# A change to a kernel

A Trainium2 kernel in raw Bass. Each change is traced through the code before it is run; then its result is given, and at the end why.

## The inputs

From the reference program:

~~~python
D_MODEL = 1024
BATCH = 1
SEQ = 512
DEPTH = 2
HEAD_DIM = 64
N_Q_HEADS = 8
N_KV_HEADS = 2
GQA_GROUP = N_Q_HEADS // N_KV_HEADS
WINDOW = 128
ROPE_THETA = 10000.0
RET_HEADS = 4
RET_QK_DIM = 128
RET_V_DIM = 2 * RET_QK_DIM
RET_CHUNK = 128
RET_THETA = 10000.0
D_FF = 4 * D_MODEL
EPS = 1e-6
ATT_Q = N_Q_HEADS * HEAD_DIM
ATT_KV = N_KV_HEADS * HEAD_DIM
RET_QK = RET_HEADS * RET_QK_DIM
RET_V = RET_HEADS * RET_V_DIM
SPLIT_SIZES = (ATT_Q, ATT_KV, ATT_KV, RET_QK, RET_QK, RET_V, RET_V, D_MODEL, D_MODEL)
W_IN = sum(SPLIT_SIZES)
SPLIT_POINTS = tuple(int(v) for v in np.cumsum(SPLIT_SIZES)[:-1])
CHUNK = 64
Q_BLOCK = 128
ATT_HEADS = 8
ATT_HEAD_DIM = 64
IDX_HEADS = 8
IDX_DIM = 64
TOPK_MAX = 256
ROPE_THETA_2 = 500000.0
ROPE_FRACTION_DIV = 4
GLA_HEADS = 4
GLA_DK = 128
GLA_DV = 256
GLA_GATE_RANK = 16
GLA_TAU = 16.0
D_FF_2 = 2816
CONV_WIDTH = 3
LN_EPS = 1e-5
DN_ALPHA = (2.0 * DEPTH) ** 0.25
DN_BETA = (8.0 * DEPTH) ** -0.25
IDXQ_WIDTH = IDX_HEADS * IDX_DIM
def setup_inputs(seed=0):
    out = dict(first_inputs(seed))
    for name, value in second_inputs(seed + 1).items():
        if name != "x":
            out[name + "_2"] = value
    return out
def setup_inputs(seed=0):
    import zlib
    import numpy as np
    out = dict(_drawn_inputs(seed))
    spreads = {}
    factors = {'sinks': 6.766,
     'gla_b_gate_2': 4.4,
     'gla_norm_g_2': 8.0,
     'b_mix_out_2': 2.699,
     'conv_b_2': 6.002}
    for name, (base, spread) in spreads.items():
        noise = np.random.default_rng([zlib.crc32(name.encode()), seed]).standard_normal(out[name].shape)
        drawn = base * np.exp(spread * noise) if base else spread * noise
        out[name] = __import__('jax').numpy.asarray(drawn.astype(out[name].dtype))
    for name, factor in factors.items():
        out[name] = (out[name] * factor).astype(out[name].dtype)
    return out
~~~

## The kernel

This version passes the check below. Parts that the changes do not touch are left out, as marked.

~~~python
from contextlib import ExitStack
import numpy as np
import concourse.bass as bass
from concourse import mybir
F32 = mybir.dt.float32
F32R = mybir.dt.float32r
I32 = mybir.dt.int32
ALU = mybir.AluOpType
ACT = mybir.ActivationFunctionType
AX = mybir.AxisListType.X
P = 128
D = 1024
S = 512
DEPTH = 2
KD = D // P
NB = S // P
EPS = 1e-6
LN_EPS = 1e-5
# ... lines 19 to 21 left out
HD = 64
WINDOW = 128
RET_HEADS, RET_QK, RET_V = 4, 128, 256
# ... lines 25 to 84 left out
VB = dict(gla_g=0, b_mix=8, ln1_g=16, ln1_b=24, ln2_g=32, ln2_b=40, conv_b=48, conv_w=92, g_final=224)
# ... lines 86 to 103 left out
CW = 1796
def _swap(pairs):
    m = np.zeros((P, P), np.float32)
    for to, of in pairs:
        m[of, to] = 1.0
    return m
def _constants():
# ... lines 111 to 119 left out
    scale = RET_QK ** -0.5
# ... lines 121 to 146 left out
class Steps:
    def __init__(self, eng, name, sem, marks, sems):
        self.eng, self.name, self.sem, self.marks, self.sems = eng, name, sem, marks, sems
        self.n = 0
    def after(self, *names, own=True):
        need = {}
        for name in names:
            if name is None or (name not in self.marks and not self.marks.get("complete")):
                continue
            who, n = self.marks[name]
            need[who] = max(need.get(who, 0), n)
        if own:
            need[self.name] = self.n
        for who, n in need.items():
            if n > 0:
                self.eng.wait_ge(self.sems[who], n)
    def done(self, instruction, *name):
        instruction.then_inc(self.sem, 1)
        self.n += 1
        if name:
            self.marks[name if len(name) > 1 else name[0]] = (self.name, self.n)
def program(nc, stream, x_in, consts_in, rot_in, vec_in, wgate_in, pos_in, out, marks):
    ctx = ExitStack()
    with ctx:
# ... lines 171 to 174 left out
        X = sb("x", [P, KD, S])
# ... lines 176 to 182 left out
        TMP = sb("tmp", [P, 4, S])
        CT = sb("ct", [P, CW])
        ROT = sb("rotary", [P, 2, S])
        VEC = sb("vec", [P, 2, VW])
        ST = sb("stats", [P, 108])
        WG = sb("w_gate", [32, S])
        PS = ctx.enter_context(nc.psum_tensor("ps", [P, 8, S], F32))
        raw_full = [sem("raw_full0"), sem("raw_full1")]
        hi_ready, lo_ready = sem("hi_ready"), sem("lo_ready")
        const_loaded, stored = sem("const_loaded"), sem("stored")
# ... lines 193 to 205 left out
        def const_dma(eng, dst, src, name):
            if n_consts[0]:
                eng.wait_ge(const_loaded, 16 * n_consts[0])
            eng.dma_start(dst, src).then_inc(const_loaded, 16)
# ... lines 210 to 212 left out
        def _(sp):
            for c in range(4):
                k = slice(2 * c, 2 * c + 2)
                sp.dma_start(X[:, k, :], x_in.rearrange("(k p) s -> p k s", p=P)[:, k, :]).then_inc(x_loaded[c], 16)
# ... lines 217 to 223 left out
            for k in range(KD):
                sp.wait_ge(sems["act"], marks.get(("b", DEPTH - 1, "ln2_x", k), ("act", 1))[1])
                sp.dma_start(out.rearrange("(k p) s -> p k s", p=P)[:, k, :], X[:, k, :]).then_inc(stored, 16)
            sp.wait_ge(stored, 16 * KD)
        @block.gpsimd
        def _(pool):
# ... lines 230 to 253 left out
        def pairs_a(l):
            out = []
            for i in range(16):
                n, j = i // 4, i % 4
                k0, nk = max(n - 1, 0), min(n + 1, 2)
                out.append(dict(nk=nk * P, q=AR[:, j, n * P:(n + 1) * P], k=AR[:, 4, k0 * P:(k0 + nk) * P],
                                v=lambda kb, k0=k0: AR[:, 5, (k0 + kb) * P:(k0 + kb + 1) * P],
                                mask=CT[:, 1796 - nk * P:1796], weight=1.0, sink=2 * j,
                                ready=[("a", l, "v_read"), ("a", l, "roped", 4)],
                                o=AR[:, 14 + j, n * P:(n + 1) * P]))
            return out
        def pairs_b(l):
            out = []
            for i in range(16):
                b, j = i // 4, i % 4
                out.append(dict(nk=(b + 1) * P, q=AR[:, j, b * P:(b + 1) * P], k=AR[:, 4 + j, 0:(b + 1) * P],
                                v=lambda kb, j=j: AR[:, 14 + kb, 2 * j * 64:(2 * j + 2) * 64],
                                mask=mask_b(b), weight=-NEG, sink=None,
                                ready=[("b", l, "mask", b)] + [("read", "b", l, "av", p, m) for p in range(2) for m in range(2)],
# ... lines 273 to 295 left out
        def _(pe):
            T = Steps(pe, "pe", sems["pe"], marks, sems)
# ... lines 298 to 301 left out
            def next_bank(name):
                b = tile[0] % ring[0]
                tile[0] += 1
                marks[("bank",) + name] = b
# ... lines 306 to 310 left out
            def gemm_tiles(n, kt, ms, xh, xl, ready, name):
                s = n % 2
                pe.wait_ge(lo_ready, n + 3)
                for m in range(ms):
                    b = next_bank(name(m))
                    T.after(bank_reader[b], own=False)
                    for k in range(kt):
                        if m == 0:
                            T.after(ready(k), own=False)
# ... lines 320 to 324 left out
                    if m == ms - 1:
                        marks[("panel", n)] = marks[name(m)]
                    yield
            def gemm(*args):
                for _ in gemm_tiles(*args):
                    pass
            def gemm_first(n, kt, ms, xh, xl, ready, name):
# ... lines 332 to 334 left out
                for b in banks:
                    T.after(bank_reader[b], own=False)
                for k in range(kt):
                    T.after(ready(k), own=False)
# ... lines 339 to 345 left out
                marks[("panel", n)] = marks[name(ms - 1)]
            def gemm_tok(*args):
                for _ in tok_tiles(*args):
                    pass
            def tok_tiles(n, ready, name):
                s = n % 2
                pe.wait_ge(lo_ready, n + 3)
                for t in range(NB):
                    if t % 2 == 0:
                        b = next_bank(name(t // 2))
                        T.after(bank_reader[b], own=False)
                    for k in range(KD):
                        if t == 0:
                            T.after(ready(k), own=False)
# ... lines 360 to 365 left out
                    if t % 2:
                        T.done(mm, *name(t // 2))
                        bank_reader[b] = ("read",) + name(t // 2)
                        if t == NB - 1:
                            marks[("panel", n)] = marks[name(1)]
                        yield
            def tok_pair(n, name, ready, t, l):
                for p in range(2):
                    yield from tok_tiles(n + p, ready, lambda m: (t, l, name, p, m))
            def column_sums(src, kt, bank, ready, after, name):
                T.after(*after, own=False)
                for k in range(kt):
                    T.after(ready(k), own=False)
                    mm = pe.matmul(PS[:, bank, :], CT[:, 128:256], src(k), start=(k == 0), stop=(k == kt - 1))
                    T.done(mm, *name, k)
                marks[name] = marks[name + (kt - 1,)]
            def token_sums(acc, bank, ready, name):
                T.after(ready, bank_reader[bank], own=False)
# ... lines 384 to 406 stand in the diff
            def attention(pairs, l, t, fillers, steps):
                ring[0] = 2
                def scores(i):
                    U, nk = pairs[i], pairs[i]["nk"]
                    for v in range(2):
                        h = slice(64 * v, 64 * v + 64)
                        T.after(*U["ready"], (t, l, "s_read", i - 1) if i else bank_reader[4 + v], own=False)
                        mm = pe.matmul(PS[:, 4 + v, 0:nk], U["q"][h], U["k"][h], start=True, stop=True)
                    T.done(mm, t, l, "s", i)
                def transposes(i):
                    nk = pairs[i]["nk"]
                    T.after((t, l, "p", i), *[(t, l, "pt_read", i - 1)] if i else bank_reader[6:8], own=False)
                    for v in range(2):
                        for c in range(0, nk, P):
                            mm = pe.transpose(PS[:, 6 + v, c:c + P], probs(i, nk)[:, v, c:c + P], CT[:, 0:128])
                    T.done(mm, t, l, "pt", i)
                def outputs(i):
                    U, n = pairs[i], pairs[i]["nk"] // P
                    T.after((t, l, "pt_read", i), (t, l, "o_read", i - 1) if i else bank_reader[2], own=False)
# ... lines 426 to 437 left out
                for _ in fillers:
# ... lines 439 to 446 left out
            def mixer_gemms(l, w, t, gates):
                for _ in gates:
                    pass
                for p in range(4):
                    (gemm if p else gemm_first)(w["wb"] + p, KD, 2, YH, YL, lambda k: (t, l, "r_lo", k), lambda m: (t, l, "wb", 2 * p + m))
                for p in range(4):
                    (gemm if p else gemm_first)(w["wo"] + p, KD, 2, XH, XL, lambda k: (t, l, "merged_lo", k),
# ... lines 454 to 460 stand in the diff
                    slot = (up_panel(ff, s if isinstance(g, int) else s + 2, per)) % 2
                    for p in range(2):
                        pe.wait_ge(lo_ready, n + p + 3)
                        if isinstance(g, int) and g == 0 and p == 0:
                            if l or t == "b":
                                pe.wait_ge(up_read, base_t)
                            for k in range(KD):
                                T.after(h_ready(k), own=False)
# ... lines 469 to 485 left out
                def down(g, s):
# ... lines 487 to 490 left out
                    for p in range(kt * 8 // 16):
                        pe.wait_ge(lo_ready, n + p + 3)
                        for m in range(ms):
                            d = p * ms + m
                            pe.wait_ge(down_added, CREDIT + base_d + 8 * g + d - 3)
                            for k in range(kt):
                                c = (k * ms + m) * P
                                sl = (slot + p) % 2
                                mm = split_products(PS[:, 4 + d % 4, :], k, k == kt - 1, WH[:, sl, c:c + P],
                                                    WL[:, sl, c:c + P], YH[:, kt * (s % 2) + k, :],
# ... lines 501 to 506 stand in the diff
                    down(2 * i, 0)
                    up(2 * i + 2, 2)
                    down(2 * i + 1, 1)
                for g in range(2 * trips, groups):
                    if g + 1 < groups:
                        up(g + 1, g + 1)
                    down(g, g)
# ... lines 514 to 516 left out
                marks[(t, l, "ffn_out")] = ("down_added", done)
                for k in range(KD):
                    marks[(t, l, "ffn_out", k)] = ("down_added", done - KD + 1 + k)
                end = ff + per * groups
                marks[("panel", end - 1)] = ("down_full", done)
                marks[("panel", end - 2)] = ("down_full", done - (4 if kt == 4 else 8))
            for l in range(DEPTH):
                w, t = at_a(l), "a"
                if l == 0:
                    T.after("ident_ones", own=False)
# ... lines 527 to 529 left out
                def swap_a(j):
                    swapped(AR[:, j, :], CT[:, 256:384], 4 + j % 2,
# ... lines 532 to 535 left out
                T.after("consts_a", own=False)
# ... lines 537 to 540 left out
                T.after(("read", t, l, "q", 5), bank_reader[6], own=False)
                for n in range(NB):
                    mm = pe.transpose(PS[:, 6, n * P:(n + 1) * P], AR[:, 18, n * P:(n + 1) * P], CT[:, 0:128])
# ... lines 544 to 546 left out
                for _ in retention_tiles(0):
# ... lines 548 to 556 left out
                def retention_swaps():
                    for j in range(8):
                        swapped(AR[:, 6 + j, :], CT[:, 384:512], 3,
# ... lines 560 to 576 left out
                def retention_squares(h):
                    column_sums(lambda e: AR[:, 2 + e, :], 2, 3, lambda e: (t, l, "r_sq", h, e),
                                [(t, l, "r_ms_read", h - 1) if h else bank_reader[3]], (t, l, "r_ms", h))
                fill = fillers()
                for h in range(RET_HEADS):
                    q, k, v = AR[:, 6 + h, :], AR[:, 10 + h, :], AR[:, 14 + 2 * (h % 2):16 + 2 * (h % 2), :].rearrange("p a (b e) -> p (a b) e", b=2)
                    run(fill)
                    T.after((t, l, "r_out_read", h - 1) if h else (t, l, "s_read", 15), own=False)
                    for c in range(NB):
# ... lines 586 to 588 left out
                    for c in range(NB):
                        mm = pe.transpose(PS[:, 5, c * P:(c + 1) * P], k[:, c * P:(c + 1) * P], CT[:, 0:128])
# ... lines 591 to 594 left out
                    T.after((t, l, "kz", h), ("read", t, l, "rv", h, 0), ("read", t, l, "rv", h, 1),
                            (t, l, "state", h - 1, 3) if h else (t, l, "pt_read", 15), own=False)
                    for c in range(NB - 1):
                        mm = pe.matmul(PS[:, 6 + c // 2, (c % 2) * 256:(c % 2) * 256 + 256], TMP[:, 1, c * P:(c + 1) * P],
# ... lines 599 to 622 left out
            for l in range(DEPTH):
# ... lines 624 to 643 left out
                for i in range(12):
                    b, j, bank = 1 + i // 4, i % 4, 4 + 2 * (i % 2)
                    T.after((t, l, "dots_read", i - 2) if i >= 2 else (t, l, "roped", 12), (t, l, "iw_read"),
                            bank_reader[7], own=False)
                    for v in range(2):
                        h = slice(64 * v, 64 * v + 64)
                        mm = pe.matmul(PS[:, bank + v, 0:(b + 1) * P], AR[h, 8 + j, b * P:(b + 1) * P],
# ... lines 651 to 666 left out
                T.after((t, l, "glr"), ("w_gate", l), own=False)
                for n in range(NB):
                    T.after((t, l, "la", n - 2) if n >= 2 else (t, l, "s_read", 15), own=False)
# ... lines 670 to 673 left out
                for n in range(NB):
                    T.after((t, l, "decay_read", n - 2) if n >= 2 else (t, l, "la", 3), own=False)
                    T.done(pe.matmul(PS[:, 4 + n % 2, :], CT[:, 384:512], AR[:, 8 + n, :], start=True, stop=True),
                           t, l, "decay", n)
                T.after((t, l, "pt_read", 15), own=False)
                for h in range(GLA_HEADS):
                    for n in range(NB):
                        mm = pe.matmul(PS[:, 6, h * 8 + 2 * n:h * 8 + 2 * n + 2], AR[:, 8 + n, h * P:(h + 1) * P],
                                       CT[:, 512:514], start=True, stop=True)
# ... lines 683 to 692 left out
                def mean(h):
                    column_sums(lambda e: AR[:, 18 + e, :], 2, 2, lambda e: (t, l, "o_copied", h, e),
                                [(t, l, "o_centered", h - 1, 1) if h else bank_reader[2]], (t, l, "o_mean", h))
                def variance(h):
                    column_sums(lambda e: TMP[:, e, :], 2, 3, lambda e: (t, l, "o_sq", h, e),
                                [(t, l, "o_ms_read", h - 1) if h else bank_reader[3]], (t, l, "o_ms", h))
                fill = fillers()
                for h in range(GLA_HEADS):
                    v = AR[:, 14 + 2 * (h % 2):16 + 2 * (h % 2), :].rearrange("p a (b e) -> p (a b) e", b=2)
                    T.after(("read", t, l, "gv", h, 0), ("read", t, l, "gv", h, 1), (t, l, "totals_read"),
                            (t, l, "kd", 3), own=False)
                    def kv(c):
# ... lines 705 to 707 left out
                        else:
                            T.after((t, l, "state", h, c - 3) if c >= 4 else ((t, l, "state", h - 1, c + 5) if h else None),
                                    own=False)
# ... lines 711 to 715 left out
                    for c in range(8):
# ... lines 717 to 719 left out
                        T.after((t, l, "state", h, c), (t, l, "o_out_read", h - 1) if h and c == 0 else None, own=False)
# ... lines 721 to 735 left out
                bank_reader[4], bank_reader[5] = (t, l, "state", 3, 5), (t, l, "state", 3, 7)
                bank_reader[6] = bank_reader[7] = (t, l, "o_out_read", 3)
                mixer_gemms(l, w, t, gates)
                ring[0] = 4
                for which in ("ln1", "ln2"):
                    if which == "ln2":
                        ffn(l, t, w["ff"], FF2_GROUPS, 2, *bases(t, l), lambda k: (t, l, "ln1_lo", k))
# ... lines 743 to 752 stand in the diff
            def hi(c, k=0, i=0, used=None):
                if not k and c >= NPANELS:
                    return
                s = c % 2
                act.wait_ge(raw_full[s], 16 * (c // 2 + 1) + 8 * k * i)
                if used is not None:
                    act.wait_ge(*used)
                elif c >= 2:
                    who, n = marks.get(("panel", c - 2), ("pe", 1))
# ... lines 762 to 766 left out
            def split_hi(dst, src, after, name):
                A.after(*after)
                A.done(act.activation(dst, src, ACT.Copy), *name)
            def squares(src, kt, dst, ready, used, name):
                for k in range(kt):
                    A.after(ready(k), used(k))
                    A.done(act.activation(dst(k), src(k), ACT.Square), *name, k)
                    yield
            def norm_squares(t, l, which, x_ready):
                return squares(lambda k: X[:, k, :], KD, lambda k: TMP[:, k % 2, :], x_ready,
                               lambda k: (t, l, which + "_acc", max(k - 2, 1)) if k >= 2 else None, (t, l, which + "_sq"))
            def root(sums, n, eps, name, after):
                A.after(*after)
                e = 96 if eps == EPS else 97
                A.done(act.activation(TMP[:, 3, :], sums, ACT.Sqrt, scale=1.0 / n, bias=ST[:, e:e + 1]), *name)
            def attention(pairs, l, t, fillers):
                def exponentials(i):
                    U, c, pr = pairs[i], 8 * (i % 2), probs(i, pairs[i]["nk"])
                    A.after((t, l, "negmax", i))
                    for v in range(2):
                        if v:
                            A.after()
                        A.done(act.activation(pr[:, v, :], pr[:, v, :], ACT.Exp, bias=ST[:, c + 2 + v:c + 3 + v],
                                              scale=HD ** -0.5, accum_out=ST[:, c + 4 + v:c + 5 + v]), t, l, "exp", i)
                    if U["sink"] is not None:
                        A.after()
                        A.done(act.activation(ST[:, c + 6:c + 8], ST[:, c + 6:c + 8], ACT.Exp), t, l, "exp", i)
# ... lines 794 to 814 left out
                for _ in fillers:
# ... lines 816 to 824 left out
            def mixer_gemms(l, w, t, gates, squared=iter(())):
                rot = next_rot(l, t)
                if rot is not None:
                    run(gates, 1)
                    if t == "a":
                        const_dma(act, CT[:, 256:CW], consts_in[1, :, 256:CW], "consts_b")
                        run(gates, 2)
                    const_dma(act, AR[:, 12, :].bitcast(I32), pos_in, ("pos", rot))
                for _ in gates:
                    pass
                if rot is not None:
# ... lines 836 to 838 left out
                    A.done(act.activation(AR[:, 12, :], AR[:, 13, :], ACT.Sin, scale=0.5), "b", rot, "sines")
                if t == "b":
                    for k in range(KD):
                        A.after()
                        A.done(act.activation(X[:, k, :], X[:, k, :], ACT.Identity, scale=DN_ALPHA,
                                              bias=VEC[:, l % 2, VB["b_mix"] + k:VB["b_mix"] + k + 1]), t, l, "x_scaled", k)
# ... lines 845 to 852 left out
            def ffn(l, t, ff, groups, kt, base_t, base_d, base_h):
# ... lines 854 to 879 left out
                def up(gc, gi, i, last=False):
# ... lines 881 to 883 left out
                    for p in range(2):
# ... lines 885 to 900 left out
                        for m in range(2):
                            j = 2 * p + m
                            act.wait_ge(up_full, t0 + j + 1)
                            if kt == 2:
# ... lines 905 to 910 left out
                                tap, bias = VB["conv_w"] + 88 + ch, VB["conv_b"] + ch
                                act.activation(AR[:, j, :], PS[:, j, :], ACT.Identity, scale=VEC[:, l % 2, bass.ds(tap, 1)],
                                               bias=VEC[:, l % 2, bass.ds(bias, 1)]).then_inc(conv_begun, 1)
# ... lines 914 to 947 left out
                    down(0, 2, i)
                    conv(2, 2, i)
                    down(1, 2, i)
                for g in range(2 * trips, groups):
                    if g + 1 < groups:
                        conv(g + 1, 0, 0)
                    down(g, 0, 0)
# ... lines 955 to 964 stand in the diff
                if (t, l, which) == ("a", 0, "n1"):
# ... lines 966 to 972 stand in the diff
                    split_hi(XH[:, k, :], src, [(t, l, which + "_scaled", k)], hn)
            const_dma(act, CT[:, 0:256], consts_in[0, :, 0:256], "ident_ones")
            const_dma(act, VEC[:, 0, :], vec_in[0], "vec0")
            for l in range(DEPTH):
                w, t = at_a(l), "a"
                if l:
                    A.after((t, l - 1, "roped", 12))
# ... lines 980 to 1007 left out
                for _ in retention_reads(0):
# ... lines 1009 to 1033 left out
                for _ in rv_reads(0):
                    pass
                reads = retention_fill_reads()
                for h in range(RET_HEADS + 1):
                    run(reads)
                    if h < RET_HEADS:
                        A.after((t, l, "rkt", h), (t, l, "kv", h - 1) if h else (t, l, "pt", 15))
                        z = CA["zeta"] + h
                        A.done(act.activation(TMP[:, 1, :], PS[:, 5, :], ACT.Copy, scale=CT[:, z:z + 1]), t, l, "kz", h)
                    if h:
                        root(PS[:, 3, :], RET_V, EPS, (t, l, "r_ms_read", h - 1), [(t, l, "r_ms", h - 1, 1), "eps"])
# ... lines 1045 to 1050 left out
                    if h < RET_HEADS:
# ... lines 1052 to 1058 left out
                        marks[(t, l, "r_out_read", h)] = ("act", A.n)
# ... lines 1060 to 1067 left out
            for l in range(DEPTH):
# ... lines 1069 to 1088 left out
                for i in range(12):
                    nk = (i // 4 + 2) * P
                    A.after((t, l, "dots", i), (t, l, "acc", 2 * (i - 2) + 1) if i >= 2 else None)
                    A.done(act.activation(probs(i, nk), PS[:, 4 + 2 * (i % 2):6 + 2 * (i % 2), 0:nk], ACT.Relu, scale=0.125),
# ... lines 1093 to 1110 left out
                for n in range(NB):
                    A.after((t, l, "gate", n), (t, l, "la", n - 2) if n >= 2 else None)
                    A.done(act.activation(TMP[:, n % 2, :], PS[:, 4 + n % 2, :], ACT.Abs))
                    A.after()
                    A.done(act.activation(TMP[:, n % 2, :], TMP[:, n % 2, :], ACT.Exp, scale=-1.0))
                    A.after()
                    A.done(act.activation(TMP[:, n % 2, :], TMP[:, n % 2, :], ACT.Ln, bias=1.0), t, l, "soft", n)
                for _ in tok_reads(w["gk"], "gk"):
                    pass
                for n in range(NB):
                    A.after((t, l, "decay", n), (t, l, "kd", n - 2) if n >= 2 else (t, l, "la", 3))
                    A.done(act.activation(TMP[:, n % 2, :], PS[:, 4 + n % 2, :], ACT.Exp), t, l, "decay_read", n)
                A.after((t, l, "totals"))
                A.done(act.activation(ST[:, 64:96], PS[:, 6, 0:32], ACT.Exp), t, l, "totals_read")
# ... lines 1125 to 1141 left out
                def gla_squares(h):
                    for e in range(2):
                        A.after((t, l, "o_centered", h, e), (t, l, "kd", 3), (t, l, "o_ms", h - 1) if h else None)
                        A.done(act.activation(TMP[:, e, :], AR[:, 18 + e, :], ACT.Square), t, l, "o_sq", h, e)
# ... lines 1146 to 1149 left out
                for _ in gv_reads(0):
                    pass
                reads = filler_reads()
                for h in range(GLA_HEADS + 1):
# ... lines 1154 to 1156 left out
                    if h:
                        root(PS[:, 3, :], GLA_DV, LN_EPS, (t, l, "o_ms_read", h - 1), [(t, l, "o_ms", h - 1), "eps"])
# ... lines 1159 to 1163 left out
                    if h < GLA_HEADS:
                        for e in range(2):
                            A.after((t, l, "g_out", h, 7), (t, l, "r_lo", 2 * h - 1) if h else None)
                            A.done(act.activation(AR[:, 18 + e, :], PS[:, 6 + e, :], ACT.Copy, scale=GLA_DK ** -0.5),
                                   t, l, "o_copied", h, e)
                        marks[(t, l, "o_out_read", h)] = ("act", A.n)
                        run(reads)
                mixer_gemms(l, w, t, gates)
                for which, gain in (("ln1", VB["ln1_g"]), ("ln2", VB["ln2_g"])):
                    for _ in squares(lambda k: X[:, k, :], KD, lambda k: TMP[:, k % 2, :], lambda k: (t, l, which + "_centered", k),
# ... lines 1174 to 1180 stand in the diff
                        A.done(act.activation(X[:, k, :], X[:, k, :], ACT.Identity, scale=VEC[:, l % 2, g:g + 1],
                                              bias=VEC[:, l % 2, g + 8:g + 9]), t, l, which + "_x", k)
                        if which == "ln1":
                            split_hi(XH[:, k, :], X[:, k, :], [], (t, l, "ln1_hi", k))
                        elif l + 1 < DEPTH:
                            split_hi(XH[:, k, :], X[:, k, :], [], (t, l + 1, "x_hi", k))
                    if which == "ln1":
                        hi(w["ff"] + 1)
                        for k in range(KD):
                            A.after((t, l, "ln1_lo", k))
                            A.done(act.activation(X[:, k, :], X[:, k, :], ACT.Copy, scale=DN_ALPHA), t, l, "x2_scaled", k)
                        ffn(l, t, w["ff"], FF2_GROUPS, 2, *bases(t, l))
        @block.vector
        def _(dve):
            V = Steps(dve, "dve", sems["dve"], marks, sems)
            dve.sem_inc(down_added, CREDIT)
            V.done(dve.memset(ST[:, 96:97], EPS))
            V.done(dve.memset(ST[:, 97:98], LN_EPS), "eps")
            def lo(dst, src, high, after, name):
                V.after(*after)
                V.done(dve.tensor_tensor(dst, src, high.bitcast(F32), ALU.subtract), *name)
            def rope(x, ps, name, after, part=TMP[:, 2, :]):
                V.after(*after)
                V.done(dve.tensor_tensor(part, ps, ROT[:, 1, :], ALU.mult))
                V.after()
                V.done(dve.tensor_tensor(x, x, ROT[:, 0, :], ALU.mult))
                V.after()
                V.done(dve.tensor_tensor(x, x, part, ALU.add), *name)
            def inverse_root(after):
                V.after(*after)
                V.done(dve.reciprocal(TMP[:, 3, :], TMP[:, 3, :]))
            def sums(src, ready, name):
                for k in range(1, KD):
                    a = src(0) if k == 1 else TMP[:, 2, :]
                    V.after(ready(0) if k == 1 else None, ready(k))
                    V.done(dve.tensor_tensor(TMP[:, 2, :], a, src(k), ALU.add), *name, k)
                    yield
            def square_sums(t, l, which):
                return sums(lambda k: TMP[:, k % 2, :], lambda k: (t, l, which + "_sq", k), (t, l, which + "_acc"))
            def x_sums(t, l, which):
                return sums(lambda k: X[:, k, :], lambda k: None, (t, l, which + "_sum"))
            def token_inverse(t, l, which):
                V.after((t, l, which + "_root"))
                V.done(dve.reciprocal(ST[:, 104:108], ST[:, 100:104]))
                V.after()
                V.done(dve.tensor_tensor(TMP[:, 3, :].rearrange("p (c i) -> p c i", c=NB),
                                         CT[:, 0:128].unsqueeze(1).broadcast_to([P, NB, P]),
                                         ST[:, 104:108].unsqueeze(2).broadcast_to([P, NB, P]), ALU.mult),
                       t, l, which + "_diagonal")
            def norm(t, l, which, gain, to_x=False):
                token_inverse(t, l, which)
                h = "h" if which == "n1" else "h2"
                spread_bank = 7 if which == "n2" else 5
                def dst(k):
                    return X[:, k, :] if to_x else TMP[:, k % 2, :]
# ... lines 1236 to 1238 left out
                for k in range(KD + 1):
                    if k < KD:
                        V.after(hi_name(k - 2) if k >= 2 else (t, l, which + "_spread"))
                        V.done(dve.scalar_tensor_tensor(dst(k), X[:, k, :], gains[:, k:k + 1], PS[:, spread_bank, :],
                                                        ALU.mult, ALU.mult), t, l, which + "_scaled", k)
# ... lines 1244 to 1247 left out
            def attention(pairs, l, t, steps, per_pair):
                def maxima(i):
# ... lines 1250 to 1252 left out
                    V.done(dve.scalar_tensor_tensor(pr, U["mask"].unsqueeze(1).broadcast_to([P, 2, nk]), U["weight"],
                                                    PS[:, 4:6, 0:nk], ALU.mult, ALU.add), t, l, "s_read", i)
                    V.after()
                    V.done(dve.tensor_reduce(ST[:, c:c + 2], pr, AX, ALU.max))
                    V.after()
                    if U["sink"] is None:
                        V.done(dve.tensor_scalar(ST[:, c + 2:c + 4], ST[:, c:c + 2], -(HD ** -0.5), None, ALU.mult),
                               t, l, "negmax", i)
                    else:
                        sinks = ST[:, 16 + U["sink"]:18 + U["sink"]]
                        V.done(dve.scalar_tensor_tensor(ST[:, c + 2:c + 4], ST[:, c:c + 2], -(HD ** -0.5), sinks,
                                                        ALU.mult, ALU.min))
                        V.after()
                        V.done(dve.tensor_tensor(ST[:, c + 6:c + 8], ST[:, c + 2:c + 4], sinks, ALU.subtract),
                               t, l, "negmax", i)
                def normalise(i):
# ... lines 1269 to 1271 left out
                    if U["sink"] is not None:
                        V.done(dve.tensor_tensor(ST[:, c + 4:c + 6], ST[:, c + 4:c + 6], ST[:, c + 6:c + 8], ALU.add))
# ... lines 1274 to 1337 left out
            def ffn(l, t, groups, kt, base_t, base_d, base_h, adding):
# ... lines 1339 to 1384 left out
                def down(gc, gi, i):
                    g = gc + gi * i
                    for m in range(8):
                        dve.wait_ge(down_full, CREDIT + base_d + 8 * g + m + 1)
                        dve.wait_ge(down_added, CREDIT + base_d + 8 * g + m - 7)
                        dve.tensor_tensor(X[:, m, :], X[:, m, :], PS[:, 4 + m % 4, :], ALU.add).then_inc(down_added, 1)
# ... lines 1391 to 1466 left out
            for l in range(DEPTH):
# ... lines 1468 to 1484 left out
                for b in range(1, NB):
                    sc = mask_b(b)
                    for h in range(8):
                        u = 8 * (b - 1) + h
                        src = probs(u // 2, (b + 1) * P)[:, u % 2, :]
                        V.after((t, l, "dots_read", u // 2))
                        wcol = ST[:, 32 + 8 * b + h:33 + 8 * b + h]
                        if h == 0:
                            V.done(dve.tensor_scalar(sc, src, wcol, None, ALU.mult), t, l, "acc", u)
                        else:
                            V.done(dve.scalar_tensor_tensor(sc, src, wcol, sc, ALU.mult, ALU.add), t, l, "acc", u)
                    V.after()
                    V.done(dve.memset(sc[0:64, b * P + 64:(b + 1) * P], NEG))
                def top_k():
                    for b in range(1, NB):
                        sc, other, best = mask_b(b), AR[:, 12, 0:(b + 1) * P], ST[:, 24:32]
                        for r in range(TOPK // 8):
                            src, dst = (sc, other) if r % 2 == 0 else (other, sc)
                            V.after((t, l, "dots", 11))
                            V.done(dve.max(best, src))
                            V.after()
                            V.done(dve.match_replace(dst, best, src, TAKEN))
# ... lines 1507 to 1512 left out
                for n in range(NB):
                    V.after((t, l, "soft", n), (t, l, "ao_hi", 3))
                    V.done(dve.scalar_tensor_tensor(AR[:, 8 + n, :], PS[:, 4 + n % 2, :], 0.0, TMP[:, n % 2, :],
                                                    ALU.min, ALU.subtract), t, l, "la", n)
                for n in range(NB):
                    V.after((t, l, "decay_read", n), *[("read", t, l, "gk", p, n // 2) for p in range(2)])
                    V.done(dve.tensor_tensor(AR[:, 4 + n, :], AR[:, 4 + n, :], TMP[:, n % 2, :], ALU.mult), t, l, "kd", n)
                def state(h, c):
# ... lines 1521 to 1526 left out
                    else:
                        V.done(dve.scalar_tensor_tensor(new, old, ST[:, 64 + 8 * h + c:65 + 8 * h + c], ps,
                                                        ALU.mult, ALU.add), t, l, "state", h, c)
                def centre(h):
                    for e in range(2):
                        V.after((t, l, "o_mean", h), (t, l, "o_copied", h, e))
                        V.done(dve.scalar_tensor_tensor(AR[:, 18 + e, :], PS[:, 2, :], -1.0 / GLA_DV, AR[:, 18 + e, :],
                                                        ALU.mult, ALU.add), t, l, "o_centered", h, e)
                def gate(h):
                    for e in range(2):
                        g = VB["gla_g"] + 2 * h + e
                        V.after((t, l, "o_sq", h, e))
                        V.done(dve.scalar_tensor_tensor(AR[:, 18 + e, :], AR[:, 18 + e, :], VEC[:, l % 2, g:g + 1],
                                                        TMP[:, 3, :], ALU.mult, ALU.mult))
                        V.after(("read", t, l, "gr", h, e))
                        V.done(dve.tensor_tensor(AR[:, 18 + e, :], AR[:, 18 + e, :], AR[:, 8 + 2 * (h % 2) + e, :], ALU.mult),
                               t, l, "r_gated", h, e)
                for h in range(GLA_HEADS + 1):
# ... lines 1545 to 1551 left out
                    if h:
                        inverse_root([(t, l, "o_ms_read", h - 1)])
# ... lines 1554 to 1561 left out
                        for e in range(2):
                            i = 2 * (h - 1) + e
                            lo(YL[:, i, :], AR[:, 18 + e, :], YH[:, i, :], [(t, l, "r_hi", i)], (t, l, "r_lo", i))
                mixer_gemms(l, t)
                for which in ("ln1", "ln2"):
                    if which == "ln2":
                        ffn(l, t, FF2_GROUPS, 2, *bases(t, l), x_sums(t, l, "ln2"))
                    for k in range(KD):
# ... lines 1570 to 1580 stand in the diff
                        elif k and l + 1 < DEPTH:
                            lo(XL[:, j, :], X[:, j, :], XH[:, j, :], [(t, l + 1, "x_hi", j)], (t, l + 1, "x_lo", j))
def kernel(**inputs):
    import concourse.bacc as bacc
    from concourse.bass_utils import run_bass_kernel_spmd
    i = {k: np.asarray(v) for k, v in inputs.items()}
    consts, rot = _constants()
    wgate = np.zeros((DEPTH, 32, S), np.float32)
    for l in range(DEPTH):
# ... lines 1590 to 1596 left out
    def build(marks):
        nc = bacc.Bacc("TRN2", target_bir_lowering=False, num_devices=1)
        args = [nc.dram_tensor(n, a.shape, mybir.dt.from_np(a.dtype), kind="ExternalInput").ap() for n, a in arrays.items()]
        args.append(nc.dram_tensor("y_t", (D, S), F32, kind="ExternalOutput").ap())
        program(nc, *args, marks)
        return nc
    marks = {}
    build(marks)
    marks["complete"] = True
    nc = build(marks)
    r = run_bass_kernel_spmd(nc, [arrays], core_ids=[0])
    return np.ascontiguousarray(r.results[0]["y_t"].T)[None]
~~~

## The check

Each version is built for the chip and then run in the instruction-level simulator with its race detector on. The run must end, and the outputs must be finite and agree with the reference within bounds. A version can fail by a data race, a semaphore race, a deadlock, NaN or inf, wrong values, a read of memory that it has not written, or a refusal by the build. The simulator fills memory that was never written with NaN and refuses most reads of bytes that still belong to an earlier tile.

## Change 1, to the kernel above

~~~diff
--- before.py
+++ after.py
@@ -384,23 +384,20 @@
                 for c in range(NB):
                     mm = pe.matmul(PS[:, bank, c:c + 1], acc[:, c * P:(c + 1) * P], CT[:, 128:129], start=True, stop=True)
                 T.done(mm, *name)
-            def column_sums_tok(src, bank, ready, name):
+            def keep_clock(bank, n):
                 T.after(bank_reader[bank], own=False)
-                for k in range(KD):
-                    T.after(ready(k), own=False)
-                    for c in range(NB):
-                        mm = pe.matmul(PS[:, bank, c:c + 1], src(k)[:, c * P:(c + 1) * P], CT[:, 128:129],
-                                       start=(k == 0 and c == 0), stop=(k == KD - 1 and c == NB - 1))
-                    T.done(mm, *name, k)
-                marks[name] = marks[name + (KD - 1,)]
+                for _ in range(n):
+                    pe.matmul(PS[:, bank, :], CT[:, 128:256], CT[:, 0:512], start=True, stop=True)
             def spread(bank, ready, name):
                 T.after(ready, bank_reader[bank], own=False)
                 T.done(pe.matmul(PS[:, bank, :], CT[:, 128:256], TMP[:, 3, :], start=True, stop=True), *name)
             def inverse_deviation(bank, t, l, which):
                 token_sums(TMP[:, 2, :], bank, (t, l, which + "_acc", KD - 1), (t, l, which + "_ms"))
                 bank_reader[bank] = (t, l, which + "_root")
+                keep_clock(bank + 1, 1)
                 spread(bank + 1, (t, l, which + "_diagonal"), (t, l, which + "_spread"))
                 bank_reader[bank + 1] = (t, l, which + "_scaled", KD - 1)
+                keep_clock(bank, 2)
             def swapped(src, perm, bank, after, name):
                 T.after(*after, own=False)
                 T.done(pe.matmul(PS[:, bank, :], perm, src, start=True, stop=True), *name)
@@ -454,7 +451,7 @@
                          lambda m: (t, l, "wo", 2 * p + m))
             def ffn(l, t, ff, groups, kt, base_t, base_d, base_h, h_ready):
                 per = 2 + (2 if kt == 4 else 1)
-                for b in range(8):
+                for b in range(4):
                     T.after(bank_reader[b], own=False)
                 def up(g, s):
                     n = up_panel(ff, g, per)
@@ -501,6 +498,8 @@
                                                     YL[:, kt * (s % 2) + k, :])
                             mm.then_inc(down_full, 1)
                 up(0, 0)
+                for b in range(4, 8):
+                    T.after(bank_reader[b], own=False)
                 trips = (groups - 1) // 2
                 with pe.Fori(0, trips) as i:
                     up(2 * i + 1, 1)
@@ -743,10 +742,11 @@
                     column_sums(lambda k: TMP[:, 2, :], 1, 4, lambda k: (t, l, which + "_sum", KD - 1), [bank_reader[4]],
                                 (t, l, which + "_mean"))
                     bank_reader[4] = (t, l, which + "_centered", KD - 1)
-                    column_sums_tok(lambda k: TMP[:, k % 2, :], 5, lambda k: (t, l, which + "_sq", k), (t, l, which + "_ms"))
+                    column_sums(lambda k: TMP[:, k % 2, :], KD, 5, lambda k: (t, l, which + "_sq", k), [bank_reader[5]],
+                                (t, l, which + "_ms"))
                     bank_reader[5] = (t, l, which + "_root")
-                    spread(6, (t, l, which + "_diagonal"), (t, l, which + "_spread"))
-                    bank_reader[6] = (t, l, which + "_scaled", KD - 1)
+                    if (which, l) != ("ln2", DEPTH - 1):
+                        keep_clock(4, 5)
         @block.scalar
         def _(act):
             A = Steps(act, "act", sems["act"], marks, sems)
@@ -955,10 +955,9 @@
             def warm_root():
                 A.after("eps")
                 A.done(act.activation(ST[:, 98:99], ST[:, 96:97], ACT.Sqrt))
-            def token_root(bank, eps, ready, name):
+            def token_root(bank, ready, name):
                 A.after(ready)
-                e = 96 if eps == EPS else 97
-                A.done(act.activation(ST[:, 100:104], PS[:, bank, 0:NB], ACT.Sqrt, scale=1.0 / D, bias=ST[:, e:e + 1]), *name)
+                A.done(act.activation(ST[:, 100:104], PS[:, bank, 0:NB], ACT.Sqrt, scale=1.0 / D, bias=ST[:, 96:97]), *name)
             def norm(t, l, which, squared, bank, to_x=False):
                 for _ in squared:
                     pass
@@ -966,7 +965,7 @@
                     const_dma(act, CT[:, 256:CW], consts_in[0, :, 256:CW], "consts_a")
                     hi(0)
                 warm_root()
-                token_root(bank, EPS, (t, l, which + "_ms"), (t, l, which + "_root"))
+                token_root(bank, (t, l, which + "_ms"), (t, l, which + "_root"))
                 for k in range(KD):
                     src = X[:, k, :] if to_x else TMP[:, k % 2, :]
                     hn = ("b", 0, "x_hi", k) if to_x else (t, l, ("h_hi" if which == "n1" else "h2_hi"), k)
@@ -1174,7 +1173,7 @@
                             lambda k: (t, l, which + "_ms", k - 2) if k >= 2 else None, (t, l, which + "_sq")):
                         pass
                     warm_root()
-                    token_root(5, LN_EPS, (t, l, which + "_ms"), (t, l, which + "_root"))
+                    root(PS[:, 5, :], D, LN_EPS, (t, l, which + "_root"), [(t, l, which + "_ms"), "eps"])
                     for k in range(KD):
                         g = gain + k
                         A.after((t, l, which + "_scaled", k))
@@ -1570,11 +1569,11 @@
                         V.after((t, l, which + "_mean"))
                         V.done(dve.scalar_tensor_tensor(X[:, k, :], PS[:, 4, :], -1.0 / D, X[:, k, :], ALU.mult, ALU.add),
                                t, l, which + "_centered", k)
-                    token_inverse(t, l, which)
+                    inverse_root([(t, l, which + "_root")])
                     for k in range(KD + 1):
                         if k < KD:
-                            V.after((t, l, which + "_sq", k), (t, l, which + "_spread"))
-                            V.done(dve.tensor_tensor(X[:, k, :], X[:, k, :], PS[:, 6, :], ALU.mult), t, l, which + "_scaled", k)
+                            V.after((t, l, which + "_sq", k))
+                            V.done(dve.tensor_tensor(X[:, k, :], X[:, k, :], TMP[:, 3, :], ALU.mult), t, l, which + "_scaled", k)
                         j = k - 1
                         if k and which == "ln1":
                             lo(XL[:, j, :], X[:, j, :], XH[:, j, :], [(t, l, "ln1_hi", j)], (t, l, "ln1_lo", j))
~~~

### Trace

1. The diff, hunk by hunk.
 - `column_sums_tok` goes. `keep_clock(bank, n)` arrives: n matmuls of `CT[:, 128:256]` against `CT[:, 0:512]` into `PS[:, bank, :]`, with no `T.done`.
 - `inverse_deviation`: one such matmul into `bank + 1` before `spread`, two into `bank` after it.
 - `ffn` on PE: `bank_reader` waits for banks 0..3 come first, those for 4..7 come after `up(0, 0)`.
 - ln1/ln2 on PE: `column_sums` into the full bank 5 replaces the token sums; the spread into bank 6 goes; `keep_clock(4, 5)` follows except after the last ln2.
 - ACT: `token_root` loses its eps argument; ln calls `root` on `PS[:, 5, :]`, writing `TMP[:, 3, :]`.
 - DVE: `inverse_root` replaces `token_inverse`; scaling reads `TMP[:, 3, :]` instead of bank 6.

2. Are the operands and accumulation of the new ln sum sound? `column_sums` with kt=8 issues `start` at k=0 and `stop` at k=7, 512 fp32 columns, exactly one bank. The stationary operand is the ones block `CT[:, 128:256]`, so each output row holds the sum over 128 partitions, accumulated over eight k. `root` scales by `1.0 / n` with n=D and bias `ST[:, 97:98]`, since LN_EPS differs from EPS. The mean square becomes a deviation, replicated on all partitions. Multiplying by its reciprocal is the same arithmetic as before.

3. Do the names line up? `column_sums` marks `(t, l, "ln1_ms", k)` and then `(t, l, "ln1_ms")`. The squares wait for `_ms, k - 2`: for k=2 that is matmul 0, for k=5 matmul 3, for k=7 matmul 5, so `TMP[:, k % 2, :]` is free when rewritten. `root` waits for `_ms` and marks `_root`; `inverse_root` waits for `_root`. The scaling has `V.after((t, l, which + "_sq", k))` with own=True, so it waits for the reciprocal. The removed `_spread` and `_diagonal` waits have no ln user left in the printed lines.

4. Can `root` overwrite `TMP[:, 3, :]` too early? For ln2, DVE has finished the ln1 scaling before it centres X for ln2. The squares wait for `_centered`, the sums for the squares, and root for the sums. For ln1 the same chain starts behind the DVE's last gate multiply, which precedes centring on its in-order stream, and each `V.after` waits for own completion. The write is ordered.

5. Do the split ffn waits leave a bank exposed? `up` writes banks j = 0..3, as ACT's `PS[:, j, :]` with `j = 2 * p + m` shows. `down` writes `4 + d % 4`, so banks 4..7, and its first call follows the moved waits. Bank 5's reader `_root` and bank 4's `_centered` are checked before `down(0, 0)`. No down write escapes. The left-out lines of `up` are not decided here.

6. Is bank 4 free for `keep_clock(4, 5)`? `bank_reader[4]` is `(t, l, which + "_centered", 7)`, and `keep_clock` waits for it. After that only PE writes bank 4 until a later product is announced. The Trainium skill states that matmuls start and complete in program order, so a later `T.done` covers the unannounced ones. The five dummies cannot land on top of a later result.

7. Same question for `inverse_deviation`. The first dummy goes into `bank + 1` after its old reader; `spread` follows with `start=True` and overwrites all 512 columns, and `_spread` is announced by that later matmul. The two dummies into `bank` wait for `_root`, the ACT read of the token sums. PSUM is clean on both sides.

8. The dummies also read SBUF: `CT[:, 0:512]`. Who writes those columns? Two DMAs fill them first: `const_dma(act, CT[:, 0:256], ..., "ident_ones")` at the start, and `const_dma(act, CT[:, 256:CW], consts_in[0, :, 256:CW], "consts_a")`. The second sits inside ACT's `norm` under `if (t, l, which) == ("a", 0, "n1")`, after the squares and before `warm_root` and `token_root`. So columns 256..511 are first filled while the very first norm is in progress.

9. What does PE wait for on that first norm? At l=0 it has `T.after("ident_ones", own=False)`, covering columns 0..255 only. The n1 norm belongs before the projections; DVE's spread bank for n1 is 5, so the call is `inverse_deviation` with bank 4. `T.after("consts_a", own=False)` appears later, behind `swap_a`'s definition and ahead of the "q" swaps. The call itself is in left-out lines (527 to 529 are the place), but a `consts_a` wait before it would leave the printed one without purpose.

10. Run it at l=0. `token_sums` waits for `_acc, 7`, the DVE sum of the last square, and issues four one-column matmuls. `keep_clock(5, 1)` then waits for `bank_reader[5]`, which carries no constant load, and reads `CT[:, 0:512]` at once. ACT issued the DMA just after the last square: 1540 columns x 4 bytes x 128 partitions, about 788 KB, nearly 2 µs of transfer beside a fixed cost of about 2 µs. The matmul starts well before its semaphore reaches 16 more. Nothing orders `CT[:, 256:512]` read by PE with the same bytes written by DMA.

11. Could a chain through ACT give the order? The two later dummies wait for `_root`, issued by ACT after the DMA instruction. Issue is not completion: the Trainium skill's DMA page says only the full increment means the data has landed. `token_root` waits for `_ms` and ACT's own count, and `hi(0)` for `raw_full`. So those two dummies are unordered with the load as well.

12. Does the value matter? The bytes may still be NaN fill, but the dummy's result in bank 5 is overwritten by `spread` with `start=True`, and bank 4's is not printed as being read before a new product. NaN would not reach the output by that route. The unwritten read and the race are the same access; the conflict of PE read against an in-flight DMA write holds on every schedule.

13. The later reload, `consts_b`, is followed on ACT by `const_dma(act, AR[:, 12, :]..., ("pos", rot))`, which waits for all prior `const_loaded` counts. ACT work after that is behind the load, so later norm dummies that wait for ACT results are ordered. The ln dummies in block b read settled constants.

14. Weighing: the ln rewrite and the bank waits hold. The fault met first is at layer 0's n1, where `keep_clock` reads columns 256..511 of `CT` while `consts_a` is being loaded. The forecast is a data race on SBUF; the next likeliest report is a read of unwritten memory by the same matmul.

Verdict before the run: it fails with a data race (chance of passing: 5 in 100).

### Result

The version failed with a data race.

~~~text
RaceCondition: Single-core race (core 0)
READ(ct) without proper synchronization with prior op WRITE(ct) that updates const_loaded to 48, but this READ only waited on const_loaded >= 32. The prior op is SDMA packets on HWDGE queue of Activation (qActDynamicHW) engines 0,1,2,3,4,5,6,7,8,9,10,11,12,13,14,15 (#2 on engine 0).
Prior Instruction I-14902 : ACT DMACopy wait:S[const_loaded]>=32 out=[dt.float32@ct_set+256:[[1796, 128], [1, 1540]]] in=[dt.float32@consts_set+256:[[1796, 128], [1, 1540]]] queue=qActDynamicHW mode=Copy oob_is_err=True cce_op=AluOpType.bypass single_packet=False ant_dge_precooked=True  update:S[const_loaded]+=16
Current Instruction I-128 :  PE Matmult out=[dt.float32@ps_set+2560:[[4096, 128], [1, 512]]] in=[dt.float32@ct_set:[[1796, 128], [1, 512]], dt.float32@ct_set+128:[[1796, 128], [1, 128]]] start_tensor_calc=True stop_tensor_calc=True tile_size=(128, 128) tile_position=(0, 0) 
~~~

## Trying a fix

Step 10 found this fault. The write that takes `const_loaded` to 48 is `consts_a`, columns 256 to 1795; the read ordered only to 32 is `keep_clock`'s, 512 columns into element 2560, bank 5. A repair must confine the moving operand to the loaded columns 0 to 255.

~~~diff
--- before.py
+++ after.py
@@ -387,6 +387,6 @@
             def keep_clock(bank, n):
                 T.after(bank_reader[bank], own=False)
-                for _ in range(n):
-                    pe.matmul(PS[:, bank, :], CT[:, 128:256], CT[:, 0:512], start=True, stop=True)
+                for _ in range(2 * n):
+                    pe.matmul(PS[:, bank, 0:256], CT[:, 128:256], CT[:, 0:256], start=True, stop=True)
             def spread(bank, ready, name):
                 T.after(ready, bank_reader[bank], own=False)
~~~

Every dummy now reads only the columns that `ident_ones` covers, which PE awaits and neither `consts_a` nor `consts_b` writes. Doubling the count keeps the total of streamed columns, without a wait on the load. The half-bank write is harmless because the later products start afresh. The remaining risk is a hidden fault in the ln rewrite or the split `ffn` waits, whose left-out lines are not decided; the printed orderings hold. Chance of passing: 87 in 100.

The patched version passed the check.

The run confirms that confining the dummies to columns 0 to 255 clears the report, and no other fault appeared; the patched version was not run on a chip. The patch cures the fault for the check: the unordered bytes are no longer read, and no wait is added. It gives up the single 512-column dummy for two of 256. Confining the operand was not the only repair, as "must" had it: a PE wait on `"consts_a"` before the first dummy would also order the read, but the dummy and the `spread` behind it would then wait for that load.

## Why change 1 failed

The rule is in the message, and the Trainium skill's DMA page agrees: data is known to have landed only at the full increment. The check asks that a read of those bytes be ordered after it even when the product is discarded. Before the change the PE's printed norm matmuls read from `CT` only columns inside 0 to 255, which the wait on `"ident_ones"` covers, and the printed wait on `"consts_a"` stood ahead of the later swaps.

By the code a chip's result would likely be unharmed: `spread` overwrites the whole bank with `start=True` before it is read. That was not run.

On a chip. Only the checker objects to this; by the code and the pages no harm to the result on a chip follows (not run).

The trace in hindsight. Steps 8 to 10 decided it: the two halves of the range that the dummy reads have separate loads. Step 9 inferred bank 4 for the call from the printed `spread_bank`, the call itself being in left-out lines; the message's output in `bank + 1` agrees with it. Step 10's "well before its semaphore reaches 16 more" is a timing guess; the message shows missing order, not measured timing. Step 11's claim about the two later dummies follows from the code but is not named in the message. Step 13 leans partly on the left-out `next_rot`; in the patched version no dummy reads a column that `consts_b` reloads. The patched version's pass agrees with steps 2 to 7 on the ln rewrite and the split bank waits, in the simulator only; neither was tested alone.

To carry over. When a dummy matmul is added to keep the PE busy, check every SBUF column it reads against the DMA that loads it and the wait that precedes it, even though its result is discarded; a constant tile loaded in parts needs the wait for each part read.
